# A change to a kernel

A Trainium2 kernel in raw Bass. Each change is traced through the code before it is run; then its result is given, and at the end why.

## The inputs

From the reference program:

~~~python
D_MODEL = 1024
BATCH = 1
SEQ = 512
DEPTH = 2
CHUNK = 64
N_META = 16
N_A_LAYERS = DEPTH // 2
N_B_LAYERS = DEPTH - N_A_LAYERS
CONV_W = 3
HEAD_DIM = 64
N_HEADS = D_MODEL // (2 * HEAD_DIM)
ROT_DIM = HEAD_DIM // 4
ROPE_THETA = 500000.0
Q_BLOCK = 128
N_GROUPS = 4
EXPERTS_PER_GROUP = 8
N_EXPERTS = N_GROUPS * EXPERTS_PER_GROUP
TOP_K = 2
D_EXPERT = 512
ROW_BLOCK = 128
EPS = 1e-6
kernel_name = "yoco_shortconv_diffattn_hiermoe"
_drawn_inputs = setup_inputs
def setup_inputs(seed: int = 0) -> dict:
    key = jax.random.key(seed)
    ks = jax.random.split(key, 24)
    d, f, e = D_MODEL, D_EXPERT, N_EXPERTS
    nrm = lambda k, shp, s: jax.random.normal(k, shp, jnp.float32) * s
    gain = lambda k, shp: 1.0 + 0.02 * jax.random.normal(k, shp, jnp.float32)
    return {
        "x": jax.random.normal(ks[0], (BATCH, SEQ, d), jnp.float32),
        "meta_tokens": nrm(ks[1], (N_META, d), 1.0),
        "a_norm": gain(ks[2], (N_A_LAYERS, d)),
        "a_w_in": nrm(ks[3], (N_A_LAYERS, d, 3 * d), d ** -0.5),
        "a_conv": nrm(ks[4], (N_A_LAYERS, CONV_W, d), CONV_W ** -0.5),
        "a_w_out": nrm(ks[5], (N_A_LAYERS, d, d), d ** -0.5),
        "kv_norm": gain(ks[6], (d,)),
        "w_kv": nrm(ks[7], (d, 2 * d), d ** -0.5),
        "b_norm": gain(ks[8], (N_B_LAYERS, d)),
        "b_w_q": nrm(ks[9], (N_B_LAYERS, d, d), d ** -0.5),
        "b_lambda": nrm(ks[10], (N_B_LAYERS, 4, HEAD_DIM), 0.1),
        "b_subln": gain(ks[11], (N_B_LAYERS, 2 * HEAD_DIM)),
        "b_w_out": nrm(ks[12], (N_B_LAYERS, d, d), d ** -0.5),
        "ffn_norm": gain(ks[13], (DEPTH, d)),
        "r_group": nrm(ks[14], (DEPTH, d, N_GROUPS), d ** -0.5),
        "r_group_b": nrm(ks[15], (DEPTH, N_GROUPS), 0.01),
        "r_expert": nrm(ks[16], (DEPTH, d, e), d ** -0.5),
        "r_expert_b": nrm(ks[17], (DEPTH, e), 0.01),
        "e_gate": nrm(ks[18], (DEPTH, e, d, f), d ** -0.5),
        "e_up": nrm(ks[19], (DEPTH, e, d, f), d ** -0.5),
        "e_down": nrm(ks[20], (DEPTH, e, f, d), f ** -0.5),
        "final_norm": gain(ks[21], (d,)),
    }
def setup_inputs(seed=0):
    import zlib
    import numpy as np
    out = dict(_drawn_inputs(seed))
    spreads = {}
    factors = {'b_norm': 3.684,
     'b_subln': 4.117,
     'r_group_b': 8.0,
     'r_expert_b': 3.019,
     'final_norm': 2.749}
    for name, (base, spread) in spreads.items():
        noise = np.random.default_rng([zlib.crc32(name.encode()), seed]).standard_normal(out[name].shape)
        drawn = base * np.exp(spread * noise) if base else spread * noise
        out[name] = __import__('jax').numpy.asarray(drawn.astype(out[name].dtype))
    for name, factor in factors.items():
        out[name] = (out[name] * factor).astype(out[name].dtype)
    return out
~~~

## The kernel

This version passes the check below. Parts that the changes do not touch are left out, as marked.

~~~python
import math
from contextlib import ExitStack
import concourse.bass as bass
from concourse import mybir
F32 = mybir.dt.float32
F32R = mybir.dt.float32r
U32 = mybir.dt.uint32
I32 = mybir.dt.int32
ALU = mybir.AluOpType
ACT = mybir.ActivationFunctionType
AX = mybir.AxisListType.X
P = 128
D = 1024
KC = D // P
SEQ, META = 512, 16
NX = SEQ // P
LEN = SEQ + META
HALF = LEN // 2
W = 512
FE = 512
FC = FE // P
G, EPG = 4, 8
E = G * EPG
HD, NH = 64, 8
ROT = HD // 4
EPS = 1e-6
LAM_INIT = 0.8 - 0.6 * math.exp(-0.3)
C = 64
NBLK = -(-LEN // C)
SPREAD = 1024
EMPTY = 4 * SPREAD
DH = D // 2
LOW_AT = 32
MAXMORE = 16
MORE_STEPS = 2 * MAXMORE + 4
RING = 6
LEAD = (0, 3, 6, 9)
EARLY = 5
UNIT = KC * W
U_IN, U_AOUT = 0, 6
U_MOE0 = U_AOUT + 4
U_KVQ = U_MOE0 + 3 * (E - len(LEAD))
U_QT = U_KVQ + 12
U_BOUT = U_QT + 1
U_MOE1 = U_BOUT + 4
U_MOE = (U_MOE0, U_MOE1)
ORDER = ("gate", "up", "down")
assert all((U_MOE[l] + 3 * u) % RING < RING - 1 for l in range(2) for u in range(2))
QUARTERS = 4
S_IN, S_AOUT = 0, 3 * KC
S_KVQ = S_AOUT + 2 * QUARTERS
S_BOUT = S_KVQ + 6 * QUARTERS
T_OUT, T_KVQ, T_BOUT = NX + 1, 2 * (NX + 1), 3 * (NX + 1)
PAIRS = E // 2
CONST = {}
# ... lines 56 to 60 left out
NCONST = _at
def rows(t):
    return P if t < NX else META
def cols(t):
    return (META + t * P, META + (t + 1) * P) if t < NX else (0, META)
class Tally:
    def __init__(self, eng, sem):
        self.eng, self.sem, self.n = eng, sem, 0
    def order(self, ins):
        ins.then_inc(self.sem, 1)
        self.n += 1
        self.eng.wait_ge(self.sem, self.n)
def build(nc, x, meta_tokens, a_norm, a_w_in, a_conv, a_w_out, kv_norm, w_kv, b_norm, b_w_q, b_lambda, b_subln,
          b_w_out, ffn_norm, r_group, r_group_b, r_expert, r_expert_b, e_gate, e_up, e_down, final_norm, table, out):
    with ExitStack() as ctx:
        def sb(name, shape, dt=F32):
            return ctx.enter_context(nc.sbuf_tensor(name, shape, dt))
        def sem(name):
            return ctx.enter_context(nc.semaphore(name))
        hn_dram = [nc.dram_tensor(f"hn_rows{l}", [(LEN, SEQ)[l], D], F32).ap() for l in range(2)]
        y_dram = [nc.dram_tensor(f"expert_rows{l}", [2 * SPREAD, D], F32).ap() for l in range(2)]
        hn_halves = [a.rearrange("r (a n) -> (r a) n", a=2) for a in hn_dram]
        y_halves = [a.rearrange("r (a n) -> (r a) n", a=2) for a in y_dram]
        with ExitStack() as names:
            parts = [names.enter_context(nc.sbuf_tensor(f"parts{i}", [P, n], F32R))
# ... lines 86 to 88 left out
        act17 = sb("act17", [P, KC * LEN])
        arena = sb("arena", [P, 2 * KC * LEN + (NX + 1) * D])
        h = sb("h", [P, NX + 1, D])
        nat = sb("nat", [P, 2, D])
# ... lines 93 to 99 left out
        rbias = sb("rbias", [P, 2, G + E])
# ... lines 101 to 103 left out
        rstd = sb("rstd", [P, 8])
# ... lines 105 to 115 left out
        actT = act17[:, :].rearrange("p (k n) -> p k n", k=KC)
# ... lines 117 to 122 left out
        logit = act17[:, 0:180].rearrange("p (t n) -> p t n", t=NX + 1)
# ... lines 124 to 127 left out
        before = act17[:, 1024:1216].rearrange("p (c n) -> p c n", n=E)
# ... lines 129 to 136 left out
        V = arena[:, KC * LEN:KC * LEN + 5 * D].rearrange("p (t n) -> p t n", n=D)
# ... lines 138 to 166 left out
        def y_in(t, k):
            if t == NX and k == 1:
                return square[0:META, :]
            return arena[0:rows(t), (2 * t + k) * D:(2 * t + k + 1) * D]
        def cst(name, r=P):
            a, n = CONST[name]
            return const[0:r, a:a + n]
        ident = cst("ident")
        ps = ctx.enter_context(nc.psum_tensor("ps", [P, 8, W], F32))
        flat = ps[:, :, :].rearrange("p b n -> p (b n)")
# ... lines 177 to 184 left out
        dve_step, act_step = sem("dve_step"), sem("act_step")
        params_ready, conv_turned, conv_ready = sem("params_ready"), sem("conv_turned"), sem("conv_ready")
        w_high_ready, w_low_ready = sem("w_high_ready"), sem("w_low_ready")
        act_high_ready, act_low_ready = sem("act_high_ready"), sem("act_low_ready")
        lam_ready, lam_exp = sem("lam_ready"), sem("lam_exp")
        squared = sem("squared")
        scaled = sem("scaled")
        rstd_ready = sem("rstd_ready")
        turned = [sem(f"turned{n}") for n in range(4)]
        turned_out = [sem(f"turned_out{n}") for n in range(4)]
        in_done, c_copied, u_taken, b_taken = sem("in_done"), sem("c_copied"), sem("u_taken"), sem("b_taken")
        out_done = sem("out_done")
        mixed = sem("mixed")
        logits_done = sem("logits_done")
        hn_stored = [[sem(f"hn_stored{l}{b}") for b in range(2)] for l in range(2)]
        shifted, exped = sem("shifted"), sem("exped")
        members, ranked = sem("members"), sem("ranked")
        placed, more_known = sem("placed"), sem("more_known")
        hidden_ready, hidden_turned = sem("hidden_ready"), sem("hidden_turned")
        tabled, rows_ready = sem("tabled"), sem("rows_ready")
        gathered = [[sem(f"gathered{l}{b}") for b in range(2)] for l in range(2)]
# ... lines 206 to 233 left out
        N_PARAM = 17
        def tiles_of(layer):
            return NX + 1 if layer == 0 else NX
        A_OUT_AT = {KC - 3: (0,), KC - 2: (1,), KC - 1: (2, 3)}
        SPLIT_ORDER = [0, 1]
# ... lines 239 to 241 left out
        SPLITS = {i: n + 1 for n, i in enumerate(SPLIT_ORDER)}
        B_OUT_AT = {n: S_BOUT + i for i, n in enumerate((1, 3, 5, 7, 9, 11, 13, 15))}
        JOBS = ([("k", f, t) for f in range(2) for t in range(NX + 1)]
                + [("v", f, t) for f in range(2) for t in range(NX + 1)]
                + [("q", f, t) for f in range(2) for t in range(NX)])
        LATE = NX - 2
        SPLIT_AFTER = {5 * u + q: S_KVQ + (u + 1) * QUARTERS + q for u in range(5) for q in range(QUARTERS)}
        META_JOBS = [p for p, j in enumerate(JOBS) if j[2] == NX]
        ROT_JOBS = [p for p, j in enumerate(JOBS) if j[0] != "v"]
        STEPS = [(i, hh) for i in range(NX) for hh in range(NH)]
        def keys(i):
            return META + P * (i + 1)
        def o_turned_at(i, a):
            return ps[:, 5 if i < LATE else 2 * (i - LATE) + a, :]
        prob_sum = small[:, 40:64].rearrange("p (b n) -> p b n", n=8)[:, 0:3:2, :]
        def score_view(n):
            i = STEPS[n][0]
            if i < NX - 1:
                return ps[:, 2 * (n % 2):2 * (n % 2) + 2, 0:keys(i)]
            return flat[:, 0:4 * W].rearrange("p (c n) -> p c n", c=2)[:, :, 0:keys(i)]
        MADE = {m + 1 for m in range(U_AOUT, U_MOE0, 2)} | {m + 1 for m in range(U_KVQ, U_QT, 2)} | {m + 1 for m in range(U_BOUT, U_MOE1, 2)} | {U_QT}
        def landing(n):
            return 16 * sum(m not in MADE for m in range(n % RING, n + 1, RING))
        def landed(eng, n):
            eng.wait_ge(ring_landed[n % RING], landing(n))
        def weight_piece(i):
            if i < S_AOUT:
                j, s = divmod(i, 3)
                n = U_IN + 3 * (j // 4) + s
                at = lambda ap: chunks(ap)[:, :, (j % 4) * P:(j % 4 + 1) * P]
                return at(ring[:, n % RING, :]), at(ring_parts[n % RING][:, :]), w_high[:, i % 2], n, None
            base, first = (U_AOUT, S_AOUT) if i < S_KVQ else (U_KVQ, S_KVQ) if i < S_BOUT else (U_BOUT, S_BOUT)
            f, q = divmod(i - first, QUARTERS)
            n = base + 2 * f
            a, b = q * UNIT // QUARTERS, (q + 1) * UNIT // QUARTERS
            return ring[:, n % RING, a:b], ring_parts[n % RING][:, a:b], ring_parts[(n + 1) % RING][:, a:b], n, n + 1
        def row_gain(i, k):
            f, q = divmod(i - S_KVQ, QUARTERS)
            return gain[:, 2 if f < 4 else 4, 2 * q + k:2 * q + k + 1]
        def turned_rows(t):
            return flat[:, t % 2 * KC * P:(t % 2 + 1) * KC * P].rearrange("p (k n) -> p k n", k=KC)
        def act_tile(i):
            group, t = divmod(i, NX + 1)
            a, b = cols(t)
            if group == 3:
                a, b = t * P, (t + 1) * P
            src = (actT, actT2, turned_rows(t), actT)[group]
            src = src[:, :, 0:rows(t)] if group == 2 else src[:, :, a:b]
            high = (front_high, front_high, third_part, front_high)[group][:, :, a:b]
            low = (act17_low, third_part, act17_low, act17_low)[group][:, :, a:b]
            if t == NX and group in (1, 2):
                high, low = packed[:, :, 0:META], packed[:, :, LOW_AT:]
            return src, high, low
        def ring_turn(ex):
            return ex - sum(e < ex for e in LEAD)
        def expert_unit(layer, q, u, part, early):
            n = U_MOE[layer] + 3 * ring_turn(2 * (q if early else EARLY) + u) + ORDER.index(part)
            return n % RING, landing(n) + (0 if early else 16 * (q - EARLY))
        def halved(ap):
            return ap.rearrange("p (a q c) -> p q a c", a=2, c=KC // 2)
        def turned_from(k):
            return k // (KC // 2) * DH + k % (KC // 2)
        def ring_uses(layer, q, u, early):
            if early:
                return U_MOE[layer] + 3 * ring_turn(2 * q + u)
            return q * 6 + (U_MOE[layer] + 3 * (u - len(LEAD)))
        def lead_done(layer, ex):
            return 2 * (len(LEAD) * layer + LEAD.index(ex))
        def lead_landing(layer, ex):
            return 32 * ((len(LEAD) + 1) * layer + 1 + LEAD.index(ex) + (ex > 0))
        def bcast(ap, n, at):
            return ap.unsqueeze(at).to_broadcast([*ap.shape[:at], n, *ap.shape[at:]])
        def load_more(eng, layer):
            eng.wait_ge(more_known, layer + 1)
            return eng.value_load(n_more_i[0:1, 0:1], min_val=0, max_val=MAXMORE)
        @block.sync
        def _(sp):
            free_at = {}
            def unit(n, src, **k):
                if n >= RING:
                    sp.wait_ge(unit_used, free_at[n % RING])
                free_at[n % RING] = n + 1
                sp.dma_start(ring[:, n % RING, :].rearrange("p (k n) -> p k n", **k), src).then_inc(ring_landed[n % RING], 16)
            def split_unit(n, src):
                unit(n, src, k=KC)
                free_at[(n + 1) % RING] = n + 2
# ... lines 328 to 330 left out
            for t in range(1, NX):
                sp.dma_start(h[:, t, :], x[0, t * P:(t + 1) * P, :]).then_inc(x_landed[t], 16)
            sp.dma_start(h[0:META, NX, :], meta_tokens).then_inc(x_landed[NX], 16)
            w_in = a_w_in[0].rearrange("(p k) n -> p k n", k=KC)
            for f in range(2):
# ... lines 336 to 340 left out
            for f in range(2):
                split_unit(U_AOUT + 2 * f, w_o[:, :, f * W:(f + 1) * W])
            def expert_load(layer, part, ex, dst, landing, piece=slice(0, UNIT)):
                w = {"gate": e_gate, "up": e_up, "down": e_down}[part][layer, ex].rearrange("o a b -> (o a) b")
                sp.dma_start(dst[:, piece], w.rearrange("(p k) n -> p (k n)", k=FC if part == "down" else KC)[:, piece]).then_inc(landing, 16)
            def experts(layer):
                done = {"gate": 2, "up": 2, "down": 3}
                def load(ex, u, part, wait):
                    n = U_MOE[layer] + 3 * u + ORDER.index(part)
                    sp.wait_ge(unit_used, free_at[n % RING] if wait is None else wait)
                    expert_load(layer, part, bass.ds(ex, 1), ring[:, n % RING, :], ring_landed[n % RING])
                    free_at[n % RING] = U_MOE[layer] + 3 * (E - len(LEAD) - 2 + u) + done[part]
# ... lines 353 to 368 left out
                def pair(q):
                    for u in range(2):
                        for part in ORDER:
                            load(q * 2 + u, u, part, q * 6 + (U_MOE[layer] + 3 * (u - len(LEAD) - 2) + done[part]))
# ... lines 373 to 427 left out
        def _(pool):
            def alone():
                pool.sem_inc(passed, 1)
# ... lines 431 to 434 left out
            for l in range(2):
                a = l * KC * (G + E)
                pool.dma_start(stage[:, a:a + KC * G], r_group[l].rearrange("(p k) n -> p (k n)", k=KC)).then_inc(param_landed, 16)
                pool.dma_start(stage[:, a + KC * G:a + KC * (G + E)], r_expert[l].rearrange("(p k) n -> p (k n)", k=KC)).then_inc(param_landed, 16)
                pool.dma_start(rbias[:, l, 0:G], r_group_b[l].partition_broadcast(P)).then_inc(param_landed, 16)
                pool.dma_start(rbias[:, l, G:], r_expert_b[l].partition_broadcast(P)).then_inc(param_landed, 16)
            pool.dma_start(stage_conv, a_conv[0].rearrange("w (j p) -> (w j) p", p=P)).then_inc(param_landed, 16)
            pool.dma_start(subln[:, :], b_subln[0].rearrange("(p o) -> p o", o=1)).then_inc(param_landed, 16)
# ... lines 443 to 448 left out
            def root_heads(i):
                pool.wait_ge(heads_meaned, i + 1)
                nc.gpsimd.tensor_tensor(small[:, 32:40], small[:, 24:32], cst("minus_half"), ALU.pow).then_inc(heads_rooted, 1)
                pool.wait_ge(heads_rooted, i + 1)
            def moe(layer):
                nt = tiles_of(layer)
                for t in range(nt):
                    pool.wait_ge(scaled, 5 * (1 + layer) + t + 1)
                    pool.dma_start(hn_dram[layer][t * P:t * P + rows(t), :], nat[0:rows(t), t % 2, :]).then_inc(hn_stored[layer][t % 2], 16)
                for b in range(2):
                    pool.wait_ge(hn_stored[layer][b], 16 * ((nt + 1 - b) // 2))
                pool.wait_ge(rows_ready, 2 * (layer + 1))
                def gather(b, column, n):
                    nc.gpsimd.tensor_copy(src_now[:, b:b + 1], src_row[:, bass.ds(column, 1)]).then_inc(index_set[layer], 1)
                    pool.wait_ge(index_set[layer], n + 1)
                    alone()
                    pool.indirect_dma_start(nat[:, b, 0:DH], None, hn_halves[layer], bass.IndirectOffsetOnAxis(src_now[:, b:b + 1], 0),
                                            bounds_check=2 * (LEN, SEQ)[layer] - 1, oob_is_err=False).then_inc(gathered[layer][b], 16)
# ... lines 467 to 518 left out
        def _(act):
            step = Tally(act, act_step)
            def root_mean_square(phase, t):
                r = rows(t)
                step.order(nc.scalar.activation(nat[0:r, t % 2, :], h[0:r, t, :], ACT.Square, scale=1.0 / math.sqrt(D),
                                                accum_out=ssq[0:r, t:t + 1]))
                nc.scalar.activation(ssq[0:r, t:t + 1], ssq[0:r, t:t + 1], ACT.Sqrt, bias=cst("eps", r)).then_inc(squared, 1)
            def norm_tile(phase, t):
                measure_tile(phase, t)
                scale_tile(phase, t)
            def measure_tile(phase, t):
                if t >= 2:
                    if phase != 2:
                        act.wait_ge(turned[phase], t - 1)
                    if phase in (1, 3):
                        act.wait_ge(hn_stored[(phase - 1) // 2][t % 2], 16 * (t // 2))
                root_mean_square(phase, t)
            def scale_tile(phase, t):
                r = rows(t)
                act.wait_ge(rstd_ready, 5 * phase + t + 1)
                nc.scalar.activation(halved(nat[0:r, t % 2, :]), h[0:r, t, :].rearrange("p (q a c) -> p q a c", a=2, c=KC // 2), ACT.Copy,
                                     scale=rstd[0:r, t:t + 1]).then_inc(scaled, 1)
            def weight_high(i):
                src, _, high, n, n_high = weight_piece(i)
# ... lines 543 to 555 left out
            def act_high(i):
                group, t = divmod(i, NX + 1)
                if group == 0:
                    act.wait_ge(turned_out[0], t + 1)
                elif group == 1:
                    act.wait_ge(b_taken, KC)
# ... lines 562 to 566 left out
                if t == NX and group in (1, 2):
                    src, high = bcast(src, 2, 2), packed[:, :, 0:LOW_AT].rearrange("p k (a n) -> p k a n", a=2)
                nc.scalar.copy(high, src).then_inc(act_high_ready, 1)
            act.wait_ge(const_landed, 32)
            for t in range(NX + 1):
# ... lines 572 to 595 left out
            def moe(layer):
                for t in range(tiles_of(layer)):
                    if t + 1 < tiles_of(layer):
                        act_high((T_OUT, T_BOUT)[layer] + t + 1)
                    act.wait_ge(mixed, (NX + 1) * layer + t + 1)
                    norm_tile(1 + 2 * layer, t)
                for k in range(2):
# ... lines 603 to 646 left out
            for p, (kind, f, t) in enumerate(JOBS):
# ... lines 648 to 658 left out
                if p <= NX:
                    act.wait_ge(rstd_ready, 5 * 2 + t + 1)
                nc.scalar.activation(dst, ps[0:r, 4 + p % 4, :], ACT.Copy, scale=rstd[0:r, t:t + 1]).then_inc(proj_copied, 1)
                if p in SPLIT_AFTER:
                    weight_high(SPLIT_AFTER[p])
            def copy_aT(n):
                i = STEPS[n][0]
                act.wait_ge(a_turned, n + 1)
                if n >= 2:
                    act.wait_ge(av_done, n - 1)
                nc.scalar.copy(probT[n % 2][:, 0:(i + 2) * P], flat[:, 4 * W:4 * W + (i + 2) * P]).then_inc(aT_copied, 1)
            def copy_o(i):
                act.wait_ge(av_done, NH * (i + 1))
                if i >= 2:
                    act.wait_ge(o_turned, 2 * (i - 1))
                nc.scalar.copy(nat[:, i % 2, :], flat[:, 6 * W:8 * W]).then_inc(o_copied, 1)
                act.wait_ge(o_copied, i + 1)
                if i == 0:
                    act.wait_ge(rot_turned, len(ROT_JOBS))
                if i >= 1:
                    act.wait_ge(o_ready, i)
                nc.scalar.activation(square, nat[:, i % 2, :], ACT.Square).then_inc(o_squared, 1)
            for n, (i, hh) in enumerate(STEPS):
                if n >= NH and n % NH == 3:
# ... lines 683 to 699 left out
                act.wait_ge(combined[1], t + 1)
                if t >= 2:
                    act.wait_ge(act_step, step.n)
                root_mean_square(4, t)
        @block.tensor
        def _(pe):
            mm = nc.tensor.matmul
            def turn(phase, t):
                r = rows(t)
                pe.wait_ge(scaled, 5 * (phase - (phase == 3)) + t + 1)
                if t >= 1:
                    pe.wait_ge(turned_out[phase], t)
                for k in range(KC):
                    last = nc.tensor.transpose(flat[:, k * P:k * P + r], nat[0:r, t % 2, turned_from(k):(k // (KC // 2) + 1) * DH:KC // 2], ident[0:r, 0:r])
                last.then_inc(turned[phase], 1)
            pe.wait_ge(const_landed, 32)
            for t in range(NX + 1):
                turn(0, t)
            pe.wait_ge(act_low_ready, NX + 1)
            for j in range(KC):
                for s in range(3):
                    g = 3 * j + s
                    if g == 2:
                        pe.wait_ge(param_landed, 16 * N_PARAM)
                        nc.tensor.transpose(ps[:, 7, 0:3 * KC], stage_conv, ident[0:3 * KC, 0:3 * KC]).then_inc(conv_turned, 1)
                    if g == 3:
                        pe.wait_ge(conv_ready, 1)
# ... lines 727 to 738 left out
                    if j % 4 == 3:
                        pe.wait_ge(in_done, g + 1)
                        pe.sem_inc(unit_used, 1)
            def meta_product(bank, n):
                w_low, w_high = (chunks(ring_parts[m % RING][:, :]) for m in (n, n + 1))
                for k in range(KC):
                    if k:
                        mm(ps[0:META, bank, :], packed[:, k, 0:META], w_low[:, k, :], start=False, stop=False)
                    last = mm(ps[0:LOW_AT + META, bank, :], packed[:, k, :], w_high[:, k, :], start=(k == 0), stop=(k == KC - 1))
                    if not k:
                        mm(ps[0:META, bank, :], packed[:, k, 0:META], w_low[:, k, :], start=False, stop=False)
                return last
            def product(bank, high, low, n, first_piece):
                w_low, w_high = (chunks(ring_parts[m % RING][:, :]) for m in (n, n + 1))
                for k in range(KC):
                    if first_piece is not None and k % 2 == 0:
                        pe.wait_ge(w_low_ready, SPLITS[first_piece + k // 2])
                    for i, (x, w) in enumerate(((high, w_high), (high, w_low), (low, w_high))):
                        last = mm(bank, x[:, k, :], w[:, k, :], start=(k == 0 and i == 0), stop=(k == KC - 1 and i == 2))
                return last
            def out_proj(layer, t):
                r, n = rows(t), (U_AOUT, U_BOUT)[layer]
                tile = (T_OUT, T_BOUT)[layer] + t
                pe.wait_ge(act_low_ready, tile + 1)
                if t >= 2:
                    pe.wait_ge(mixed, (NX + 1) * layer + t - 1)
                b = 4 + 2 * (t % 2)
                _, high, low = act_tile(tile)
                for f in range(2):
                    last = meta_product(b + f, n + 2 * f) if t == NX else product(ps[0:r, b + f, :], high, low, n + 2 * f, (S_AOUT, S_BOUT)[layer] + f * QUARTERS if t == 0 else None)
                last.then_inc(out_done, 1)
            def logits(layer, t):
                r = rows(t)
                pe.wait_ge(turned_out[1 + 2 * layer], t + 1)
                a = cols(t)[0]
                for k in range(KC):
                    last = mm(ps[0:r, 2, t * (G + E):(t + 1) * (G + E)], actT[:, k, a:a + r], wr[:, layer, k, :],
                              start=(k == 0), stop=(k == KC - 1))
                last.then_inc(logits_done, 1)
            def gate_up(b, pair_w, halfway=None):
                for k in range(KC):
                    a, c = divmod(k, KC // 2)
                    x = xT[:, b, (2 * c + a) * C:(2 * c + a + 1) * C]
                    for f in range(2):
                        w = pair_w[:, :, k * FE:(k + 1) * FE].rearrange("p g (m q i) -> p g q m i", q=2, i=2)[:, :, f]
                        last = mm(ps[f * C:(f + 1) * C, 2 + b, :].rearrange("p (g m i) -> p g m i", g=2, i=2), x, w, start=(k == 0), stop=(k == KC - 1))
                    if halfway is not None and k == KC // 2 - 1:
                        last.then_inc(halfway, 1)
                return last
            def turn_block(b):
                pe.sem_inc(passed, 1)
                for c in range(KC // 2):
                    last = nc.tensor.transpose(ps[:, b, c * P:(c + 1) * P], nat[:, b, c:DH:KC // 2], ident)
                return last
            def turn_hidden(b):
                pe.sem_inc(passed, 1)
                for c in range(2):
                    last = nc.tensor.transpose(ps[:, 4 + b, c * P:(c + 1) * P], hidden[:, b, c:FE // 2:2], ident)
                return last
            def down(b, w):
                for f in range(FC):
                    a, c = divmod(f, 2)
                    for o in range(2):
                        last = mm(ps[o * C:(o + 1) * C, 6 + b, :], hT[:, b, (2 * c + a) * C:(2 * c + a + 1) * C],
                                  w[:, f * D + o * DH:f * D + (o + 1) * DH], start=(f == 0), stop=(f == FC - 1))
                return last
            def table_rows(column, nt):
                for n in range(2 * nt):
                    for f in range(2):
                        last = mm(ps[f * C:(f + 1) * C, 2, column:column + E], at_slot[:, n, :], row_of[:, n, :],
                                  start=(n == 0), stop=(n == 2 * nt - 1))
                return last
            def moe(layer):
                nt = tiles_of(layer)
                ph = 1 + 2 * layer
                for t in range(nt):
                    if layer == 1 and t == 0:
                        pe.wait_ge(exp_done, 2 * len(STEPS))
                        for a in range(2):
                            turn_o(LATE, a)
                    out_proj(layer, t)
                    if layer == 1 and t == 0:
                        for a in range(2):
                            turn_o(NX - 1, a)
                        pe.wait_ge(o_copied, NX)
                    if layer == 1 and t == 1:
                        pe.wait_ge(oT_copied, 2 * NX)
                    if t == nt - 1:
                        pe.wait_ge(out_done, (NX + 1) * layer + nt)
                        pe.sem_inc(unit_used, 4)
                    if t == 0:
                        pe.wait_ge(params_ready, 4)
                    if t >= 1:
                        turn(ph, t - 1)
                    if t >= 2:
                        logits(layer, t - 2)
                turn(ph, nt - 1)
                logits(layer, nt - 2)
                logits(layer, nt - 1)
                pe.wait_ge(members, layer + 1)
                span = (nt + 1) * E
                mm(ps[:, 3, 0:span], cst("upper"), member[:, 0:nt + 1, :].rearrange("p t e -> p (t e)"), start=True, stop=False)
                mm(ps[:, 3, 0:span], cst("ones"), before[:, 0:nt + 1, :].rearrange("p t e -> p (t e)"), start=False, stop=True
                   ).then_inc(ranked, 1)
                pe.wait_ge(placed, layer + 1)
                table_rows(0, nt).then_inc(tabled, 1)
                def pair(q, early, last_pair):
# ... lines 846 to 899 left out
            def turn_stream(t):
                r = rows(t)
                pe.wait_ge(combined[0], t + 1)
                if t >= 2:
                    pe.wait_ge(act_low_ready, T_KVQ + t - 1)
                for k in range(KC):
                    last = nc.tensor.transpose(turned_rows(t)[:, k, 0:r], h[0:r, t, k:D:KC], ident[0:r, 0:r])
                last.then_inc(turned[2], 1)
            def project(p):
# ... lines 909 to 915 left out
                if p <= NX:
                    pe.wait_ge(act_low_ready, T_KVQ + t + 1)
                _, high, low = act_tile(T_KVQ + t)
                last = meta_product(4 + p % 4, U_KVQ + 2 * u) if t == NX else product(ps[0:r, 4 + p % 4, :], high, low, U_KVQ + 2 * u, S_KVQ + u * QUARTERS if t == 0 else None)
# ... lines 920 to 923 left out
            def turn_rot(n):
                _, f, t = JOBS[ROT_JOBS[n]]
                r = rows(t)
                pe.wait_ge(roped, n + 1)
                if n >= 2:
                    pe.wait_ge(rot_copied, n - 1)
                for c in range(4):
                    last = nc.tensor.transpose(ps[:, 2 + n % 2, c * P:c * P + r], knat[0:r, n % 2, c * P:(c + 1) * P], ident[0:r, 0:r])
                last.then_inc(rot_turned, 1)
# ... lines 933 to 958 left out
            def turn_a(n):
                i = STEPS[n][0]
                pe.wait_ge(a_ready, n + 1)
                if n >= 1:
                    pe.wait_ge(aT_copied, n)
                for j in range(i + 1):
                    nc.tensor.transpose(flat[:, 4 * W + j * P:4 * W + (j + 1) * P], prob[:, n % 3, 0, META + j * P:META + (j + 1) * P], ident)
                nc.tensor.transpose(flat[:, 4 * W + (i + 1) * P:4 * W + (i + 2) * P], prob[:, n % 3, 0, 0:P], ident).then_inc(a_turned, 1)
            def weigh(n):
                i, hh = STEPS[n]
                pe.wait_ge(aT_copied, n + 1)
                if hh == 0 and i >= 1:
                    pe.wait_ge(o_copied, i)
                o = flat[:, 6 * W + hh * P:6 * W + (hh + 1) * P]
                mm(o, probT[n % 2][:, (i + 1) * P:(i + 2) * P], V[:, NX, hh * P:(hh + 1) * P], start=True, stop=False)
                for j in range(i + 1):
                    last = mm(o, probT[n % 2][:, j * P:(j + 1) * P], V[:, j, hh * P:(hh + 1) * P], start=False, stop=(j == i))
                last.then_inc(av_done, 1)
            def turn_o(i, a):
                pe.wait_ge(o_ready, i + 1)
                for k in range(KC // 2):
                    c = a * KC // 2 + k
                    last = nc.tensor.transpose(o_turned_at(i, a)[:, k * P:(k + 1) * P], nat[:, i % 2, c * P:(c + 1) * P], ident)
                last.then_inc(o_turned, 1)
# ... lines 983 to 1007 left out
        def _(dve):
            v = nc.vector
            step = Tally(dve, dve_step)
            order = step.order
            def rstd_tile(phase, t):
                r = rows(t)
                dve.wait_ge(squared, 5 * phase + t + 1)
                v.reciprocal(rstd[0:r, t:t + 1], ssq[0:r, t:t + 1]).then_inc(rstd_ready, 1)
            def gained(dst, t, g):
                r = rows(t)
                return v.tensor_tensor(dst, flat[:, 0:KC * P].rearrange("p (k n) -> p k n", k=KC)[:, :, 0:r],
                                       bcast(gain[:, g, :], r, 2), ALU.mult)
            def weight_low(i):
                src, low, high, _, _ = weight_piece(i)
                dve.wait_ge(w_high_ready, SPLITS[i])
                if S_KVQ <= i < S_BOUT:
                    for k in range(2):
                        part = slice(k * W, (k + 1) * W)
                        last = v.scalar_tensor_tensor(low[:, part], src[:, part], row_gain(i, k), high[:, part], ALU.mult, ALU.subtract)
                else:
                    last = v.tensor_tensor(low, src, high, ALU.subtract)
                last.then_inc(w_low_ready, 1)
            def act_low(i):
                src, high, low = act_tile(i)
                dve.wait_ge(act_high_ready, i + 1)
                return v.tensor_tensor(low, src, high, ALU.subtract).then_inc(act_low_ready, 1)
            dve.wait_ge(const_landed, 32)
            rstd_tile(0, 0)
            for t in range(NX + 1):
                if t < NX:
                    rstd_tile(0, t + 1)
                dve.wait_ge(turned[0], t + 1)
                gained(actT[:, :, cols(t)[0]:cols(t)[1]], t, 0).then_inc(turned_out[0], 1)
                if t >= 1:
                    act_low(t - 1)
# ... lines 1043 to 1081 left out
            def first_max(vals, n, width, top, index, onehot):
                tmp = work[:, 0:n, 0:width]
                iota = bcast(cst("iota")[:, 0:width], n, 1)
                order(v.tensor_reduce(top, vals, AX, ALU.max))
                order(v.tensor_tensor(tmp, vals, bcast(top, width, 2), ALU.is_equal))
                order(v.scalar_tensor_tensor(tmp, tmp, -100.0, bcast(cst("iota100")[:, 0:width], n, 1), ALU.mult, ALU.add))
                order(v.tensor_reduce(index, tmp, AX, ALU.min))
                order(v.tensor_tensor(onehot, iota, bcast(index, width, 2), ALU.is_equal))
            def moe(layer):
                nt = tiles_of(layer)
                ph = 1 + 2 * layer
                def add_tile(t):
                    r, b = rows(t), 4 + 2 * (t % 2)
                    dve.wait_ge(out_done, (NX + 1) * layer + t + 1)
                    if t == NX:
                        order(v.tensor_tensor(h[0:r, t, :], h[0:r, t, :], flat[LOW_AT:LOW_AT + r, b * W:(b + 2) * W], ALU.add))
                    v.tensor_tensor(h[0:r, t, :], h[0:r, t, :], flat[0:r, b * W:(b + 2) * W], ALU.add).then_inc(mixed, 1)
                def take_tile(t):
                    dve.wait_ge(turned[ph], t + 1)
                    gained(actT[:, :, cols(t)[0]:cols(t)[1]], t, ph).then_inc(turned_out[ph], 1)
                for t in range(nt):
                    if t + 1 < nt:
                        act_low((T_OUT, T_BOUT)[layer] + t + 1)
                    add_tile(t)
                    if t >= 1:
                        take_tile(t - 1)
                    rstd_tile(ph, t)
                take_tile(nt - 1)
                dve.wait_ge(logits_done, (NX + 1) * layer + nt)
                lg = ps[:, 2, 0:nt * (G + E)].rearrange("p (t n) -> p t n", t=nt)
                if nt > NX:
                    order(v.memset(logit[:, NX, :], 0.0))
                    v.tensor_tensor(logit[0:META, NX, :], lg[0:META, NX, :], rbias[0:META, layer, :], ALU.add).then_inc(dve_step, 1)
                    step.n += 1
                order(v.tensor_tensor(logit[:, 0:NX, :], lg[:, 0:NX, :], bcast(rbias[:, layer, :], NX, 1), ALU.add))
                L = logit[:, 0:nt, :]
                gtop, gidx, psum_g, e1 = rv[:, 0, 0:nt], rv[:, 1, 0:nt], rv[:, 2, 0:nt], rv[:, 3, 0:nt]
                v0, v1, i0, i1, pg = (rv[:, c, 0:nt] for c in range(4, 9))
                ghot = hot[:, 0, 0:nt, 0:G]
                first_max(L[:, :, 0:G], nt, G, gtop, gidx, ghot)
                ex = cand[:, 0:nt, 0:G]
                v.tensor_tensor(ex, L[:, :, 0:G], bcast(gtop, G, 2), ALU.subtract).then_inc(shifted, 1)
                prod = work[:, 0:nt, :]
                order(v.tensor_tensor(prod.rearrange("p t (g e) -> p t g e", g=G), L[:, :, G:].rearrange("p t (g e) -> p t g e", g=G),
# ... lines 1126 to 1155 left out
                order(v.tensor_reduce(ranks, work[:, 0:2 * nt, :], AX, ALU.add))
                v.tensor_tensor(at_slot[:, 0:2 * nt, :], bcast(cst("slot"), 2 * nt, 1), bcast(ranks, C, 2), ALU.is_equal).then_inc(placed, 1)
                order(v.tensor_copy(counted[:, :], ps[0:1, 3, nt * E:(nt + 1) * E]))
                flags = spread.rearrange("p (b e) -> p b e", e=E)
# ... lines 1160 to 1171 left out
                def row_numbers(table, t3, dst, src, note):
                    add, row, fold = (t3[:, c, :] for c in range(3))
                    note(v.tensor_scalar(add, table, 0.0, float(EMPTY), ALU.is_equal, ALU.mult))
                    note(v.scalar_tensor_tensor(row, table, -1.0, add, ALU.add, ALU.add))
                    note(v.tensor_scalar(fold, row, float(SPREAD), -2.0 * SPREAD, ALU.is_ge, ALU.mult))
                    note(v.tensor_scalar(row, row, 2.0, cst("half"), ALU.mult, ALU.add))
                    return v.tensor_copy(dst, row), v.tensor_tensor(src, row, fold, ALU.add)
# ... lines 1179 to 1181 left out
                def take_x(b):
                    shape = dict(c=KC // 2, a=2)
                    g = block_gain[:, layer, :].rearrange("p (a c) -> p c a", a=2)
                    return v.tensor_tensor(xT[:, b, :].rearrange("p (c a n) -> p c a n", **shape),
                                           ps[:, b, :].rearrange("p (c a n) -> p c a n", **shape), bcast(g, C, 3), ALU.mult)
                def pair(q, last):
                    for u in range(2):
                        dve.wait_ge(silu_ready, E * layer + q * 2 + u + 1)
                        v.tensor_tensor(hidden[:, u, :], silu[:, u, :], ps[:, 2 + u, FE // 2:], ALU.mult).then_inc(hidden_ready, 1)
                        if not (last and u == 1):
                            dve.wait_ge(x_turned, E * layer + q * 2 + u + 2)
                            take_x(1 - u).then_inc(xT_ready, 1)
# ... lines 1194 to 1206 left out
                    def mo(ins):
                        nonlocal n0
                        ins.then_inc(more_order, 1)
                        n0 += 1
                        dve.wait_ge(more_order, n0)
# ... lines 1212 to 1234 left out
            def combine(layer, t):
                r = rows(t)
                dve.wait_ge(y_landed[layer][t], 32)
                order(v.scalar_tensor_tensor(h[0:r, t, :], y_in(t, 0), gate[0:r, 0, t:t + 1], h[0:r, t, :], ALU.mult, ALU.add))
                v.scalar_tensor_tensor(h[0:r, t, :], y_in(t, 1), gate[0:r, 1, t:t + 1], h[0:r, t, :], ALU.mult, ALU.add
                                       ).then_inc(combined[layer], 1)
# ... lines 1241 to 1249 left out
            def rotate(n):
# ... lines 1251 to 1256 left out
                X = knat[0:r, n % 2, :].rearrange("p (g d) -> p g d", d=HD)[:, :, 0:ROT]
                A = rope[0:r, 0:8 * ROT].rearrange("p (g d) -> p g d", g=8)
                B = rope[0:r, 8 * ROT:16 * ROT].rearrange("p (g d) -> p g d", g=8)
# ... lines 1260 to 1266 left out
            def take_rot(n):
                kind, f, t = JOBS[ROT_JOBS[n]]
                r = rows(t)
                dve.wait_ge(rot_turned, n + 1)
                dst, a = (kT, cols(t)[0]) if kind == "k" else (qT, t * P)
                src = ps[:, 2 + n % 2, :].rearrange("p (c n) -> p c n", c=4)[:, :, 0:r]
                v.tensor_copy(dst[:, 4 * f:4 * f + 4, a:a + r], src).then_inc(rot_copied, 1)
            def add_meta(p):
                kind, f, _ = JOBS[p]
                dst = V[0:META, NX, f * W:(f + 1) * W] if kind == "v" else knat[0:META, ROT_JOBS.index(p) % 2, :]
                dve.wait_ge(proj_copied, p + 1)
                v.scalar_tensor_tensor(dst, ps[LOW_AT:LOW_AT + META, 4 + p % 4, :], rstd[0:META, NX:NX + 1], dst,
                                       ALU.mult, ALU.add).then_inc(meta_added, 1)
                dve.wait_ge(meta_added, META_JOBS.index(p) + 1)
# ... lines 1281 to 1294 left out
            def maxima(n):
                i = STEPS[n][0]
                s = score_view(n)
                for c0, c1 in ((0, 2),) if i < NX - 1 else ((0, 1), (1, 2)):
                    dve.wait_ge(scores_done, 2 * n + c1)
                    order(v.memset(s[0:HD, c0:c1, keys(i) - HD:keys(i)], -3.4028235e38))
                    o = 4 + 2 * (n % 2)
                    v.tensor_reduce(small[:, o + c0:o + c1], s[:, c0:c1, :], AX, ALU.max, negate=True).then_inc(max_ready, c1 - c0)
            def difference(n):
                k = keys(STEPS[n][0])
                i, hh = STEPS[n]
                ratio, second = small[:, 12:13], small[:, 48 + n % 3:49 + n % 3]
                dve.wait_ge(exp_done, 2 * n + 2)
                if n:
                    dve.wait_ge(a_ready, n)
                order(v.reciprocal(small[:, 13:14], second))
                order(v.tensor_scalar(ratio, prob_sum[:, i % 2, hh:hh + 1], small[:, 13:14], lam[:, 5:6], ALU.mult, ALU.mult))
                v.scalar_tensor_tensor(prob[:, n % 3, 0, 0:k], prob[:, n % 3, 1, 0:k], ratio, prob[:, n % 3, 0, 0:k],
                                       ALU.mult, ALU.add).then_inc(a_ready, 1)
            def mean_heads(i):
                dve.wait_ge(o_squared, i + 1)
                order(v.tensor_reduce(small[:, 16:24], square.rearrange("p (h d) -> p h d", d=P), AX, ALU.add))
                sums = prob_sum[:, i % 2, :]
                order(v.scalar_tensor_tensor(small[:, 24:32], sums, EPS, sums, ALU.mult, ALU.mult))
                v.scalar_tensor_tensor(small[:, 24:32], small[:, 16:24], 1.0 / P, small[:, 24:32], ALU.mult, ALU.add).then_inc(heads_meaned, 1)
            def norm_heads(i):
                dve.wait_ge(heads_rooted, i + 1)
                o = nat[:, i % 2, :].rearrange("p (h d) -> p h d", d=P)
                v.tensor_tensor(o, o, bcast(small[:, 32:40], P, 2), ALU.mult).then_inc(o_ready, 1)
            def take_o(i, a):
                dve.wait_ge(o_turned, 2 * i + a + 1)
                v.tensor_scalar(actT[:, a * KC // 2:(a + 1) * KC // 2, i * P:(i + 1) * P], o_turned_at(i, a).rearrange("p (k n) -> p k n", k=KC // 2), subln[:, :], None,
                                ALU.mult).then_inc(oT_copied, 1)
# ... lines 1328 to 1358 left out
_INS = ["x", "meta_tokens", "a_norm", "a_w_in", "a_conv", "a_w_out", "kv_norm", "w_kv", "b_norm", "b_w_q", "b_lambda", "b_subln",
# ... lines 1360 to 1363 left out
    def put(name, values):
        a, n = CONST[name]
        t[:, a:a + n] = values
# ... lines 1367 to 1391 left out
def kernel(**inputs):
# ... lines 1393 to 1397 left out
    for name in _INS:
        a = _np.ascontiguousarray(inputs[name])
        arrays[f"in_{name}"] = a
        args.append(nc.dram_tensor(f"in_{name}", a.shape, mybir.dt.from_np(a.dtype), kind="ExternalInput").ap())
    table = constants()
    arrays["in_table"] = table
    args.append(nc.dram_tensor("in_table", table.shape, F32, kind="ExternalInput").ap())
    args.append(nc.dram_tensor("out", (1, SEQ, D), F32, kind="ExternalOutput").ap())
# ... lines 1406 to 1409 left out
~~~

## The check

Each version is built for the chip and then run in the instruction-level simulator with its race detector on. The run must end, and the outputs must be finite and agree with the reference within bounds. A version can fail by a data race, a semaphore race, a deadlock, NaN or inf, wrong values, a read of memory that it has not written, or a refusal by the build. The simulator fills memory that was never written with NaN and refuses most reads of bytes that still belong to an earlier tile.

## Change 1, to the kernel above

~~~diff
--- before.py
+++ after.py
@@ -193,7 +193,7 @@
         turned = [sem(f"turned{n}") for n in range(4)]
         turned_out = [sem(f"turned_out{n}") for n in range(4)]
         in_done, c_copied, u_taken, b_taken = sem("in_done"), sem("c_copied"), sem("u_taken"), sem("b_taken")
-        out_done = sem("out_done")
+        out_done, out_half = sem("out_done"), sem("out_half")
         mixed = sem("mixed")
         logits_done = sem("logits_done")
         hn_stored = [[sem(f"hn_stored{l}{b}") for b in range(2)] for l in range(2)]
@@ -278,6 +278,8 @@
         def row_gain(i, k):
             f, q = divmod(i - S_KVQ, QUARTERS)
             return gain[:, 2 if f < 4 else 4, 2 * q + k:2 * q + k + 1]
+        def router_cols(layer, t):
+            return cols(t) if layer == 0 else (t * P, (t + 1) * P)
         def turned_rows(t):
             return flat[:, t % 2 * KC * P:(t % 2 + 1) * KC * P].rearrange("p (k n) -> p k n", k=KC)
         def act_tile(i):
@@ -528,7 +530,7 @@
                 scale_tile(phase, t)
             def measure_tile(phase, t):
                 if t >= 2:
-                    if phase != 2:
+                    if phase == 0:
                         act.wait_ge(turned[phase], t - 1)
                     if phase in (1, 3):
                         act.wait_ge(hn_stored[(phase - 1) // 2][t % 2], 16 * (t // 2))
@@ -706,11 +708,15 @@
             mm = nc.tensor.matmul
             def turn(phase, t):
                 r = rows(t)
-                pe.wait_ge(scaled, 5 * (phase - (phase == 3)) + t + 1)
+                if phase == 0:
+                    pe.wait_ge(scaled, t + 1)
+                else:
+                    pe.wait_ge(mixed, (NX + 1) * (phase // 2) + t + 1)
                 if t >= 1:
                     pe.wait_ge(turned_out[phase], t)
                 for k in range(KC):
-                    last = nc.tensor.transpose(flat[:, k * P:k * P + r], nat[0:r, t % 2, turned_from(k):(k // (KC // 2) + 1) * DH:KC // 2], ident[0:r, 0:r])
+                    rows_in = nat[0:r, t % 2, turned_from(k):(k // (KC // 2) + 1) * DH:KC // 2] if phase == 0 else h[0:r, t, k:D:KC]
+                    last = nc.tensor.transpose(flat[:, k * P:k * P + r], rows_in, ident[0:r, 0:r])
                 last.then_inc(turned[phase], 1)
             pe.wait_ge(const_landed, 32)
             for t in range(NX + 1):
@@ -756,21 +762,24 @@
                     for i, (x, w) in enumerate(((high, w_high), (high, w_low), (low, w_high))):
                         last = mm(bank, x[:, k, :], w[:, k, :], start=(k == 0 and i == 0), stop=(k == KC - 1 and i == 2))
                 return last
-            def out_proj(layer, t):
+            def out_proj(layer, t, f):
                 r, n = rows(t), (U_AOUT, U_BOUT)[layer]
                 tile = (T_OUT, T_BOUT)[layer] + t
-                pe.wait_ge(act_low_ready, tile + 1)
-                if t >= 2:
-                    pe.wait_ge(mixed, (NX + 1) * layer + t - 1)
+                if f == 0:
+                    pe.wait_ge(act_low_ready, tile + 1)
+                    if t >= 2:
+                        pe.wait_ge(mixed, (NX + 1) * layer + t - 1)
                 b = 4 + 2 * (t % 2)
                 _, high, low = act_tile(tile)
-                for f in range(2):
-                    last = meta_product(b + f, n + 2 * f) if t == NX else product(ps[0:r, b + f, :], high, low, n + 2 * f, (S_AOUT, S_BOUT)[layer] + f * QUARTERS if t == 0 else None)
-                last.then_inc(out_done, 1)
+                last = meta_product(b + f, n + 2 * f) if t == NX else product(ps[0:r, b + f, :], high, low, n + 2 * f, (S_AOUT, S_BOUT)[layer] + f * QUARTERS if t == 0 else None)
+                if f == 1:
+                    last.then_inc(out_done, 1)
+                elif t == NX:
+                    last.then_inc(out_half, 1)
             def logits(layer, t):
                 r = rows(t)
                 pe.wait_ge(turned_out[1 + 2 * layer], t + 1)
-                a = cols(t)[0]
+                a = router_cols(layer, t)[0]
                 for k in range(KC):
                     last = mm(ps[0:r, 2, t * (G + E):(t + 1) * (G + E)], actT[:, k, a:a + r], wr[:, layer, k, :],
                               start=(k == 0), stop=(k == KC - 1))
@@ -816,7 +825,10 @@
                         pe.wait_ge(exp_done, 2 * len(STEPS))
                         for a in range(2):
                             turn_o(LATE, a)
-                    out_proj(layer, t)
+                    out_proj(layer, t, 0)
+                    if t >= 1:
+                        turn(ph, t - 1)
+                    out_proj(layer, t, 1)
                     if layer == 1 and t == 0:
                         for a in range(2):
                             turn_o(NX - 1, a)
@@ -829,11 +841,8 @@
                     if t == 0:
                         pe.wait_ge(params_ready, 4)
                     if t >= 1:
-                        turn(ph, t - 1)
-                    if t >= 2:
-                        logits(layer, t - 2)
+                        logits(layer, t - 1)
                 turn(ph, nt - 1)
-                logits(layer, nt - 2)
                 logits(layer, nt - 1)
                 pe.wait_ge(members, layer + 1)
                 span = (nt + 1) * E
@@ -1092,28 +1101,42 @@
                 ph = 1 + 2 * layer
                 def add_tile(t):
                     r, b = rows(t), 4 + 2 * (t % 2)
-                    dve.wait_ge(out_done, (NX + 1) * layer + t + 1)
                     if t == NX:
-                        order(v.tensor_tensor(h[0:r, t, :], h[0:r, t, :], flat[LOW_AT:LOW_AT + r, b * W:(b + 2) * W], ALU.add))
-                    v.tensor_tensor(h[0:r, t, :], h[0:r, t, :], flat[0:r, b * W:(b + 2) * W], ALU.add).then_inc(mixed, 1)
+                        for f in range(2):
+                            dve.wait_ge((out_half, out_done)[f], (1, NX + 1)[f])
+                            for a in (LOW_AT, 0):
+                                part = slice(f * W, (f + 1) * W)
+                                add = v.tensor_tensor(h[0:r, t, part], h[0:r, t, part], ps[a:a + r, b + f, :], ALU.add)
+                                if (f, a) != (1, 0):
+                                    order(add)
+                        add.then_inc(mixed, 1)
+                    else:
+                        dve.wait_ge(out_done, (NX + 1) * layer + t + 1)
+                        v.tensor_tensor(h[0:r, t, :], h[0:r, t, :], flat[0:r, b * W:(b + 2) * W], ALU.add).then_inc(mixed, 1)
                 def take_tile(t):
                     dve.wait_ge(turned[ph], t + 1)
-                    gained(actT[:, :, cols(t)[0]:cols(t)[1]], t, ph).then_inc(turned_out[ph], 1)
+                    a, b = router_cols(layer, t)
+                    gained(actT[:, :, a:b], t, ph).then_inc(turned_out[ph], 1)
                 for t in range(nt):
+                    if t >= 1:
+                        rstd_tile(ph, t - 1)
                     if t + 1 < nt:
                         act_low((T_OUT, T_BOUT)[layer] + t + 1)
-                    add_tile(t)
                     if t >= 1:
                         take_tile(t - 1)
-                    rstd_tile(ph, t)
+                    add_tile(t)
                 take_tile(nt - 1)
+                rstd_tile(ph, nt - 1)
                 dve.wait_ge(logits_done, (NX + 1) * layer + nt)
                 lg = ps[:, 2, 0:nt * (G + E)].rearrange("p (t n) -> p t n", t=nt)
+                dve.wait_ge(rstd_ready, 5 * ph + nt)
                 if nt > NX:
                     order(v.memset(logit[:, NX, :], 0.0))
-                    v.tensor_tensor(logit[0:META, NX, :], lg[0:META, NX, :], rbias[0:META, layer, :], ALU.add).then_inc(dve_step, 1)
+                    v.scalar_tensor_tensor(logit[0:META, NX, :], lg[0:META, NX, :], rstd[0:META, NX:NX + 1], rbias[0:META, layer, :],
+                                           ALU.mult, ALU.add).then_inc(dve_step, 1)
                     step.n += 1
-                order(v.tensor_tensor(logit[:, 0:NX, :], lg[:, 0:NX, :], bcast(rbias[:, layer, :], NX, 1), ALU.add))
+                order(v.tensor_tensor(logit[:, 0:NX, :], lg[:, 0:NX, :], bcast(rstd[:, 0:NX], G + E, 2), ALU.mult))
+                order(v.tensor_tensor(logit[:, 0:NX, :], logit[:, 0:NX, :], bcast(rbias[:, layer, :], NX, 1), ALU.add))
                 L = logit[:, 0:nt, :]
                 gtop, gidx, psum_g, e1 = rv[:, 0, 0:nt], rv[:, 1, 0:nt], rv[:, 2, 0:nt], rv[:, 3, 0:nt]
                 v0, v1, i0, i1, pg = (rv[:, c, 0:nt] for c in range(4, 9))
~~~

### Trace

1. The hunks, in order.
 - Semaphores: adds `out_half`.
 - `router_cols(layer, t)`: `cols(t)` for layer 0, `(t*P, (t+1)*P)` for layer 1.
 - `measure_tile`: the `turned` wait stays for phase 0 only.
 - `turn`: for phases 1 and 3 it waits on `mixed` and transposes `h` instead of `nat`, into banks 0 and 1.
 - `out_proj`: takes `f`; `out_half` rises after half 0 of tile NX.
 - `logits`: reads `actT` at `router_cols`.
 - PE `moe`: `turn(ph, t-1)` sits between the two halves; `logits(t-1)` comes one tile earlier.
 - DVE `moe`: `add_tile` is split for tile NX, `take_tile(t-1)` goes before `add_tile(t)`, `rstd_tile` is later, and the logits get multiplied by `rstd`.

2. Arithmetic. Before, `actT` held gain times normalised rows. Now it holds gain times raw `h`, and each row of logits is multiplied by `rstd[:, t]`. The row factor commutes with the sum over D, and the bias is added after the product in both branches. `bcast(rstd[:, 0:NX], G + E, 2)` is [128, 4, 36], the shape of `lg[:, 0:NX, :]`. The meta branch uses `rstd[0:META, NX:NX+1]` as scalar with mult, then add. Each instruction has one PSUM tensor input, so both are legal on VectorE.

3. Is the column order of the transposes the same? `halved` puts h index 8q+4a+c at nat index 512a+4q+c. The old slice for k=5 starts at 512+1 with step 4, which is h index 8q+5. The new slice `h[0:r, t, 5:D:8]` is the same 128 elements. Expert rows still come from `nat` through `hn_dram`, with `scaled` counted as before.

4. Who wrote `h` before `turn` reads it? The wait is `mixed >= 5*(phase//2)+t+1`: phase 1, t=0 gives 1; phase 1, t=4 gives 5; phase 3, t=0 gives 6 and t=3 gives 9. Layer 0 raises `mixed` five times and layer 1 four, so each value means `add_tile(t)` has finished. `combine` writes `h` only after `take_tile` waited on `turned`, so the PE reads are over by then.

5. Is the dropped `turned` wait needed for `nat`? In phases 1 and 3 PE no longer reads `nat` in `turn`. The remaining reader is the store, and `hn_stored >= 16*(t//2)` stays. At phase 3, t=0 the Square writes `nat[:, 0]` after `mixed` 6, which follows `out_proj(1, 0, 1)`, itself after `turn_o(LATE)` on PE. t=1 writes `nat[:, 1]` after `mixed` 7, which follows `turn_o(NX-1)`. TensorE matmuls complete in program order, by the Trainium skill's TensorE page. Closed.

6. Layer 1, t=1: `turn(3, 0)` now precedes `pe.wait_ge(oT_copied, 2 * NX)`. Banks 0 and 1 held `o_turned_at(LATE, a)`, since LATE is 2 and `2*(i-LATE)+a` gives 0 and 1. Can `take_o(LATE, a)` still be reading them? A guard now is `mixed >= 6`, raised by `add_tile(0)` on DVE. The printed `moe` loop issues no `take_o`, and its `act_low(T_BOUT+3)` needs the columns `take_o` fills, so every `take_o` is issued ahead of the loop. The VectorE queue is strict FIFO per the Trainium skill's PSUM page, and `take_o` is itself waited through semaphores before `act_high` of later tiles. So `mixed` 6 lies behind those reads. Banks 2 and 3 held tile NX-1; `logits(1, 0)` writes bank 2 after the unchanged `oT_copied` wait at t=1. No collision follows.

7. Earlier `take_tile`: does it overwrite operands still in use? For group 3, source and low part are both at `t*P`, with `actT` over `act17` and `act17_low` apparently the same bytes under F32R. `take_tile(t-1)` in iteration t now runs before `out_proj(1, t)` is known done. The old `cols(t-1)` would reach 16 columns into tile t. The new range, for t=2, is 128 to 256, entirely tile 1, whose `out_proj` was waited for in `add_tile(1)` through `out_done`. The last, `take_tile(3)`, writes 384 to 512 after `add_tile(3)`. Layer 0 uses `front_high`, `third_part` and `packed` as operands, with `actT` neither source nor part; tile NX is in `packed`. `logits` uses the same `router_cols`, behind `turned_out >= t+1`.

8. Banks in layer 0. The turns use 0 and 1, each behind `turned_out >= t`. Logits use bank 2, first read after `logits_done` reaches nt. The first turn at t=1 follows `out_proj(0, 0, *)`, which needs `act_high` of group 1 behind `b_taken >= KC`, so the input product's banks are drained. For `out_proj`, the wait `mixed >= 5*layer+t-1` at f=0 covers both banks of the pair for f=1.

9. Split of tile NX. b is 4; PE finishes bank 4 and raises `out_half` to 1, then turns tile 3 in banks 0 and 1, then writes bank 5 while DVE reads bank 4. DVE reads bank 5 after `out_done >= 5`. Four adds run: rows 32:48 and 0:16 for each half, three through `order`, the last raising `mixed` once. Layer 1 has nt=4 and never reaches t=NX, so the absolute counts 1 and 5 suffice and `out_half` rises once.

10. Is there a cycle? Iteration t on DVE: `rstd_tile(t-1)` needs `squared`, which ACT raises after `mixed` t, from iteration t-1. ACT then gets `rstd_ready`, scales, and issues `act_high(t+1)`, which DVE's `act_low(t+1)` awaits. `take_tile(t-1)` needs `turn(t-1)`, which needs only `out_proj(t, 0)` (act_low of tile t, made in iteration t-1) and `turned_out >= t-1`. `add_tile(t)` then needs `out_proj(t, 1)`, which has no DVE wait past t=0. `logits(t-1)` needs `take_tile(t-1)`, already passed. For t=1 the layer 1 wait on `oT_copied` 8 is met by `take_o` before the loop. At the tail, `turn(nt-1)` follows `add_tile(nt-1)`, then `take_tile`, then `rstd_tile(nt-1)`, whose `squared` does not depend on PE. No cycle. Parts of ACT `moe` and `act_high` are unprinted; the printed waits suffice.

11. Reads of `rstd` and `logit`. `dve.wait_ge(rstd_ready, 5 * ph + nt)` is 10 for layer 0 and 19 for layer 1, equal to the increments of three full phases plus four. It covers the same-engine read after the reciprocals. `logit` lies over `act17` columns 0:180, and `logits_done` ends every PE read of `actT` before the memset. The in-place bias add follows an `order`, and the meta branch's increment is counted in `step.n`.

12. Forecast. The riskiest new access is the `turn(3, 0)` write to banks 0 and 1 ahead of the `oT_copied` wait, closed by `mixed >= 6` behind the DVE queue. Next is the earlier `take_tile` write in layer 1, closed by `router_cols`. No fault was found; the version is expected to pass.

Verdict before the run: it passes the check (chance of passing: 86 in 100).

### Result

The version passed the check. It also gave the right result on a Trainium2 chip.

## Why change 1 passed

A near version failed with a data race:

~~~text
RaceCondition: Single-core race (core 0)
WRITE(act17) without proper synchronization with prior op READ(parts6) which is PE instruction #3650, but this WRITE is only synchronized with PE instructions through #3647.
Prior Instruction I-5803 :  PE Matmult out=[dt.float32@ps_set+3584:[[4096, 128], [1, 512]]] in=[dt.float32r@parts2_set:[[4096, 128], [1, 512]], dt.float32r@parts6_set+128:[[4224, 128], [1, 128]]] start_tensor_calc=False stop_tensor_calc=False tile_size=(128, 128) tile_position=(0, 0) 
[cut]
~~~

From that version to this one:

~~~diff
--- before.py
+++ after.py
@@ -279,4 +279,6 @@
             f, q = divmod(i - S_KVQ, QUARTERS)
             return gain[:, 2 if f < 4 else 4, 2 * q + k:2 * q + k + 1]
+        def router_cols(layer, t):
+            return cols(t) if layer == 0 else (t * P, (t + 1) * P)
         def turned_rows(t):
             return flat[:, t % 2 * KC * P:(t % 2 + 1) * KC * P].rearrange("p (k n) -> p k n", k=KC)
@@ -778,5 +780,5 @@
                 r = rows(t)
                 pe.wait_ge(turned_out[1 + 2 * layer], t + 1)
-                a = cols(t)[0]
+                a = router_cols(layer, t)[0]
                 for k in range(KC):
                     last = mm(ps[0:r, 2, t * (G + E):(t + 1) * (G + E)], actT[:, k, a:a + r], wr[:, layer, k, :],
@@ -1114,5 +1116,6 @@
                 def take_tile(t):
                     dve.wait_ge(turned[ph], t + 1)
-                    gained(actT[:, :, cols(t)[0]:cols(t)[1]], t, ph).then_inc(turned_out[ph], 1)
+                    a, b = router_cols(layer, t)
+                    gained(actT[:, :, a:b], t, ph).then_inc(turned_out[ph], 1)
                 for t in range(nt):
                     if t >= 1:
~~~

The easiest place to break is layer 1's `take_tile(t-1)`, which now runs before `add_tile(t)`. It writes the gained rows into `actT`. Layer 1's `out_proj` takes its low part of tile t (`act17_low`) from columns `t * P` to `(t + 1) * P` of the same bytes.

With `add_tile(t)` behind it, the wait on PE inside it is `dve.wait_ge(turned[ph], t + 1)`, which the earlier kernel also had. PE raises that semaphore in `turn(ph, t - 1)`, between the halves of `out_proj(1, t)`. Half 0 is therefore done, and half 1 still has to read tile t's columns.

`router_cols` keeps layer 1's write at `(t * P, (t + 1) * P)`, so `take_tile(0)` covers 0 to 128 and tile 1 starts at 128.

The near version used `cols(t)`, so it wrote 16 to 144. Its message names a matmul into `ps` at 3584, which is bank 7, with `parts6` from column 128 and row length 4224 = 8 × 528. That fits `out_proj(1, 1, 1)` at k = 0. Of the lines that differ, only `take_tile` writes `act17`. `take_tile(0)` overlaps tile 1 at 128 to 144, and #3650 is the third PE instruction after #3647, which fits the last transpose of `turn(3, 0)`.

The earlier kernel also wrote `cols(t)`, but there `add_tile(t)` with its `out_done` wait came first. The rule, that a write must be synchronized with another engine's earlier reads of its bytes, comes from the message. `logits` uses the same `router_cols`, so it reads what was written.

The trace in hindsight. Step 7 decided it: it named the 16-column reach of `cols(t-1)` and the missing `out_done` order. Its "apparently the same bytes" was a guess, and the message's act17/parts6 pair supports it.

Step 2, "Each instruction has one PSUM tensor input": the bias add for tiles 0 to 3 has none; it reads `logit` and `rbias`, both SBUF.

Step 10, "needs only `out_proj(t, 0)`" and `turned_out`: `turn(t-1)` also waits for `mixed` at `(NX + 1) * layer + t`. `add_tile(t-1)` meets that in the previous iteration, so the absence of a cycle stands.

Steps 6, 8 and 10 rested partly on left-out lines: where `take_o` is issued, and ACT's `moe` and `act_high`. The pass settles these orders for the simulator; the chip run gave the right result.

To carry over. When a write in place is moved ahead of a wait for an operation split in two, compare the exact columns it writes with those the second half still reads, layer by layer, offsets such as the 16 meta columns included.
